# A change to a kernel

A Trainium2 kernel in raw Bass. Each change is traced through the code before it is run; then its result is given, and at the end why.

## The inputs

From the reference program:

~~~python
D_MODEL = 1024
BATCH = 1
SEQ = 512
DEPTH = 1
GRID_W = 64
CTX_LEN = 256
HG_HEADS = 4
HG_DK = 128
HG_DV = 128
HG_KEY = HG_HEADS * HG_DK
HG_VAL = HG_HEADS * HG_DV
HG_CHUNK = 64
ATT_HEADS = 8
ATT_KV_HEADS = 2
ATT_HEAD_DIM = 64
ATT_GROUPS = ATT_HEADS // ATT_KV_HEADS
ATT_Q = ATT_HEADS * ATT_HEAD_DIM
ATT_KV = ATT_KV_HEADS * ATT_HEAD_DIM
Q_BLOCK = 128
ROPE_AXIS_DIM = ATT_HEAD_DIM // 2
ROPE_THETA = 10000.0
N_EXPERTS = 16
EC_CAPACITY_FACTOR = 2
EXPERT_FF = 1024
IN_SPLITS = (HG_KEY, HG_KEY, HG_KEY, HG_VAL, HG_VAL, ATT_Q, ATT_KV, ATT_KV, D_MODEL, D_MODEL)
IN_COLS = 3 * HG_KEY + 2 * HG_VAL + ATT_Q + 2 * ATT_KV + 2 * D_MODEL
N_MOD = 6
NORM_EPS = 1e-6
HEAD_DIM = 64
N_ATTN_HEADS = 8
N_KV_GROUPS = 2
HEADS_PER_GROUP = N_ATTN_HEADS // N_KV_GROUPS
ATTN_WIDTH = N_ATTN_HEADS * HEAD_DIM
CONV_WIDTH = D_MODEL - ATTN_WIDTH
KV_WIDTH = N_KV_GROUPS * HEAD_DIM
N_BRANCH = 3
CMP_BLOCK = 32
CMP_STRIDE = 16
CMP_HIDDEN = 4 * HEAD_DIM
SEL_BLOCK = 64
WINDOW = 512
def setup_inputs(seed=0):
    out = dict(first_inputs(seed))
    for name, value in second_inputs(seed + 1).items():
        if name != "x":
            out[name + "_2"] = value
    return out
def setup_inputs(seed=0):
    import zlib
    import numpy as np
    out = dict(_drawn_inputs(seed))
    spreads = {}
    factors = {'ctx': 4.917,
     'b_mod': 3.23,
     'hg_norm_g': 3.653,
     'q_norm_g': 8.0,
     'k_norm_g': 8.0,
     'g_mix_norm_2': 3.026,
     'g_q_2': 8.0,
     'g_k_2': 8.0,
     'b_cmp1_2': 8.0,
     'b_cmp2_2': 30.916,
     'g_out_2': 4.507,
     'g_ffn_norm_2': 4.195}
    for name, (base, spread) in spreads.items():
        noise = np.random.default_rng([zlib.crc32(name.encode()), seed]).standard_normal(out[name].shape)
        drawn = base * np.exp(spread * noise) if base else spread * noise
        out[name] = __import__('jax').numpy.asarray(drawn.astype(out[name].dtype))
    for name, factor in factors.items():
        out[name] = (out[name] * factor).astype(out[name].dtype)
    return out
~~~

## The kernel

This version passes the check below. Parts that the changes do not touch are left out, as marked.

~~~python
import itertools
from contextlib import ExitStack
import numpy as np
import concourse.bass as bass
from concourse import mybir
F32 = mybir.dt.float32
F32R = mybir.dt.float32r
U8 = mybir.dt.uint8
U32 = mybir.dt.uint32
ALU = mybir.AluOpType
ACT = mybir.ActivationFunctionType
AX = mybir.AxisListType.X
NS = 8
LEVELS = [64, 32, 16, 8, 4, 2, 1]
EPS = 1e-6
# ... lines 16 to 21 stand in the diff
class Signal:
    def __init__(self, sem):
        self.sem, self.n, self.at, self.known, self.total = sem, 0, {}, False, 0
    def up(self, key=None):
        self.n += 1
        if key is not None:
            assert self.at.get(key, self.n) == self.n, key
            self.at[key] = self.n
        return 1
    def also(self, key):
        self.at[key] = self.n
    def __getitem__(self, key):
        return self.sem, self.at[key] if self.known else 1
    @property
    def last(self):
        return self.sem, self.n
    @property
    def end(self):
        return self.sem, self.total if self.known else 1
class Silent:
    def __getattr__(self, name):
        return self
    def __call__(self, *args, **kwargs):
        return self
class Area:
    def __init__(self, nc, lo, hi):
        self.nc, self.at, self.hi = nc, lo, hi
    def take(self, name, shape, dt=F32):
        words = -(-int(np.prod(shape[1:])) * mybir.dt.size(dt) // 4)
        words = -(-words // 8) * 8
        assert self.at + words <= self.hi, (name, self.at + words - self.hi)
        t = self.nc.alloc_sbuf_tensor_at(name, list(shape), dt, offset=BASE + 4 * self.at)
        self.at += words
        return t.ap()
class Ring:
    FIRST = (0, 6, 2, 0, 4, 3)
# ... lines 58 to 62 left out
        self.slots, self.value, self.before, self.free = [], [], [], {}
# ... lines 64 to 161 left out
def program(nc, d, out):
# ... lines 163 to 220 left out
    xT, sq, rinv = top.take("xT", [128, 8, 512]), top.take("sq", [128, 2, 512]), top.take("rinv", [128, 512])
# ... lines 222 to 252 left out
    rr2 = m9.take("rr2", [128, 32])
# ... lines 254 to 274 left out
    cN, rm, cT, eps = sq[:, 0, :], sq[:, 1, :], ss[:, 0:4], ss[:, 7:8]
    spare = ss[:, 6:7]
# ... lines 277 to 301 left out
    def bank(key):
        b, n = where.get(key, (0, 2))
        return PS[:, 512 * b:512 * (b + n)]
# ... lines 305 to 326 left out
    pe_sel, act_sel, dve_sel = signal("pe_sel"), signal("act_sel"), signal("dve_sel")
# ... lines 328 to 374 left out
    def pe(T):
        every, six = Banks(0, 8), Banks(0, 6)
        def turn(dst, src, k=128):
            return T.transpose(dst, src, ident[0:k, 0:k])
# ... lines 379 to 765 left out
        def router():
# ... lines 767 to 773 left out
            b = pool.take(T, "square", act_moe["rms"])
            T.wait_ge(*dve_moe["sums"])
            for i in range(4):
                mm = T.matmul(b[:, 8 * i:8 * i + 8], rinv[:, 128 * i:128 * i + 128], ones[:, 0:8], start=True, stop=True)
# ... lines 778 to 789 left out
            for n, (src, h) in enumerate(((gv, 0), (ifl, 0), (gr, 1), (ifl, 1))):
                for e2 in range(2):
                    mm = T.matmul(b[64 * e2:64 * e2 + 64, 8 * n:8 * n + 8], src, ident[0:64, 32 * h + e2:32 * h + 16:2],
# ... lines 793 to 888 left out
        def select():
            early, pool, four = Banks(0, 8), Banks(4, 8), Banks(0, 4)
            T.wait_ge(*dve_sec["qn", 1])
            for i in range(4):
                b = early.take(T, ("q2T", i), act_sel["q2T", i])
# ... lines 894 to 896 left out
            for v, src in enumerate((ksw, kww)):
                b = early.take(T, ("k2T", v), act_sel["k2T", v])
                for i in range(4):
                    mm = turn(b[:, 128 * i:128 * i + 128], src[:, i, 0:128])
                mm.then_inc(pe_sel.sem, pe_sel.up(("k2T", v)))
            b = early.take(T, "vc2", act_sel["rinv"])
            for k in range(4):
                T.wait_ge(*act_sel["vc2", k])
                T.matmul(b, ones, sq[:, k % 2, :], start=(k == 0), stop=(k == 3)) \
                    .then_inc(pe_sel.sem, pe_sel.up(("vc2", k)))
            T.wait_ge(*dve_sel["blk"])
            b = early.take(T, "hdk", act_sel["hdk"])
# ... lines 909 to 917 left out
            T.wait_ge(*act_sel["k2T", 1])
            T.wait_ge(*act_sel["dist"])
            T.wait_ge(*pool_sec["slopes"])
            def scores(m):
                i, j, v = sel_steps[m]
                nk = 128 * (i + 1)
                b = four.take(T, ("s2", m), act_sel["e", m], 2)
# ... lines 925 to 932 left out
            def compress1():
                b = pool.take(T, "hdn", act_sel["hdn"])
                T.wait_ge(*act_sel["hdk"])
# ... lines 936 to 938 left out
            def compress2():
                T.wait_ge(*act_sel["hdn"])
                for v in range(2):
                    b = pool.take(T, ("kc", v), dve_sel["kc", v])
# ... lines 943 to 947 left out
            def compress3():
                b = pool.take(T, "kcT", act_sel["kcT"])
                T.wait_ge(*dve_sel["kcn"])
                turn(b[:, 0:32], kcm[:, 0, :], 32).then_inc(pe_sel.sem, pe_sel.up("kcT"))
            def c_scores(i):
                T.wait_ge(*act_sel["kcT"])
                b = pool.take(T, ("cs", i), dve_sel["cs", i], 2)
# ... lines 955 to 960 left out
            def c_turn(i):
                b = pool.take(T, ("cpT", i), dve_sel["cpT", i], 2)
                T.wait_ge(*dve_sel["cp", i])
# ... lines 964 to 966 left out
            def turn2(m):
                i, j, v = sel_steps[m]
                T.wait_ge(*dve_sel["sc", m])
                for g in range(2):
                    b = pool.take(T, ("pT2", m, g), (dve_sel if v * g else act_sel)["pT", m, g])
# ... lines 972 to 974 left out
            def values2(m):
                i = sel_steps[m][0]
                b = pool.take(T, ("o2", i), dve_sel["mx", i])
                T.wait_ge(*dve_sel["cpT", i])
# ... lines 979 to 982 left out
                for v, vt in enumerate((ksw, kww)):
                    T.wait_ge(*act_sel["pT", m - 1 + v, 1 - v])
                    if v:
                        T.wait_ge(*dve_sel["pT", m, 1])
# ... lines 987 to 992 left out
            def square2(i):
                b = pool.take(T, ("tot2", i), dve_sel["tot", i] if i else act_sel["rms2", 0])
                T.wait_ge(*act_sel["sqa", i])
# ... lines 996 to 1002 left out
        def ffn():
# ... lines 1004 to 1006 left out
            for n, (key, *_) in enumerate(ffn_chunks):
                if key[0] == "wo2":
# ... lines 1009 to 1013 left out
                    if t == 7:
                        pool = Banks(0, 8)
                        for i in range(4):
                            for q in range(2):
                                if (i, q) == (1, 0):
                                    total3(total, 1)
                                if (i, q) == (2, 1):
                                    b = pool.take(T, "sum3", act_ffn["rinv"])
# ... lines 1022 to 1128 left out
    def load_rows(E, first, n, done):
        at = [0, 0]
        for i, (t, name, k) in enumerate(((0, "c", 8), (0, "c_ctx", 8), (0, "norm1_g", 8), (0, "norm2_g", 8),
# ... lines 1132 to 1135 left out
            src = d[name].rearrange("(r p) -> r p", p=128)
            if first <= i < first + n and name == "g_out_2":
                E.dma_start(rows[at[t]:at[t] + 4, t, :].rearrange("j (g e) -> j g e", g=2),
                            d[name][0:512].rearrange("(g j e) -> j g e", g=2, e=64)).then_inc(done, 16)
                E.dma_start(rows[at[t] + 4:at[t] + 8, t, :], src[4:8]).then_inc(done, 16)
            elif first <= i < first + n:
                E.dma_start(rows[at[t]:at[t] + k, t, :], src).then_inc(done, 16)
            at[t] += k
    def act(A):
# ... lines 1145 to 1150 left out
        def inverse_root(to, src, scale, s, key, bias=None):
            A.activation(to, src, ACT.Ln, bias=eps if bias is None else bias, scale=scale).then_inc(s.sem, s.up())
            A.wait_ge(*s.last)
            A.activation(to, to, ACT.Exp, scale=-0.5).then_inc(s.sem, s.up(key))
        def setup():
# ... lines 1156 to 1164 left out
            def root(a, z):
                A.wait_ge(*dve_in["ms", a])
                A.activation(ss[:, a:z], ss[:, a:z], ACT.Sqrt).then_inc(s.sem, s.up(("rms", a)))
            def tokens(k):
                A.wait_ge(*pe_in["hx", k])
                A.activation(hT[:, k, 256:768], bank(("hx", k)), ACT.Identity, bias=modc[:, k, 0:1],
# ... lines 1171 to 1180 left out
            root(2, 6)
# ... lines 1182 to 1187 left out
            root(0, 2)
            A.wait_ge(*dve_in["lb"])
            A.activation(lbt[:, 1:3, :], lbt[:, 1:3, :], ACT.Exp).then_inc(s.sem, s.up("lb"))
# ... lines 1191 to 1195 left out
            for k in range(8):
                A.wait_ge(*pe_in["hc", k | 1])
                b = bank(("hc", k & 6))[:, 256 * (k % 2):256 * (k % 2) + 256]
                for to, key in ((hT[:, k, 0:256], "hc"), (hSc[:, k, :], "hic")):
                    A.activation(to, b, ACT.Identity, bias=modc[:, k, 1:2], scale=A1[:, 1, k:k + 1]) \
                        .then_inc(s.sem, s.up((key, k)))
        def qkv():
            s = act_in
            def root(name, n):
                A.wait_ge(*dve_in["ms", name])
                A.activation(rr[:, 0:n], rr[:, 0:n], ACT.Sqrt).then_inc(s.sem, s.up(("rms", name)))
# ... lines 1207 to 1211 left out
            root("q", 32)
# ... lines 1213 to 1218 left out
            root("k", 12)
# ... lines 1220 to 1227 left out
        def attention():
            s = act_att
            def scores(u):
# ... lines 1231 to 1234 left out
                for g in range(2):
                    c = A.activation(pb[n % 2][:, g, 384 * kh:384 * kh + 384], bank(("s", u))[:, 512 * g:512 * g + 384], ACT.Exp,
                                     bias=st[:, n % 2, 0, kh, g:g + 1], accum_out=st[:, n % 2, 1, kh, g:g + 1])
                c.then_inc(s.sem, s.up(("e", u)))
            def scale(n):
                A.wait_ge(*dve_att["gap", n])
                A.activation(st[:, n % 2, 3], st[:, n % 2, 3], ACT.Exp).then_inc(s.sem, s.up(("gap", n)))
# ... lines 1242 to 1265 left out
        def prepare(q):
# ... lines 1267 to 1303 left out
            A.activation(LF, LF, ACT.Ln).then_inc(s.sem, s.up(("ln", q)))
# ... lines 1305 to 1315 left out
            if r == 0:
                A.wait_ge(*dve_scan["l6", q])
                A.activation(LF, LF, ACT.Exp).then_inc(s.sem, s.up(("lf", q)))
            else:
                A.wait_ge(*dve_scan["gg", q])
                A.activation(LF, GG, ACT.Exp).then_inc(s.sem, s.up(("lf", q)))
# ... lines 1322 to 1325 left out
            if r == 0:
                A.activation(qe, GG[:, :, 256:768], ACT.Exp).then_inc(s.sem, s.up(("x1", q)))
            else:
                A.wait_ge(*dve_scan["x1", q])
                A.activation(qe, qe, ACT.Exp).then_inc(s.sem, s.up(("x1", q)))
            A.activation(dec, dec, ACT.Exp).then_inc(s.sem, s.up(("dec", q)))
# ... lines 1332 to 1334 left out
        def combine(q):
            s = act_scan
            hp, r = divmod(q, 2)
            def level(l):
                if l < 7:
                    A.wait_ge(*pool_scan["x", q, l])
                    A.activation(Xs[l % 2], Xs[l % 2], ACT.Exp).then_inc(s.sem, s.up(("x", q, l)))
# ... lines 1342 to 1362 left out
        def mix():
# ... lines 1364 to 1405 left out
                        A.dma_start(xk, d["x"].rearrange("(t p) n -> p t n", p=128)).then_inc(s_x2, 16)
                else:
                    t = key[1]
                    A.wait_ge(*dve_mix["y", t])
                    if t >= 4:
                        A.wait_ge(*pe_mix["sums", 0])
                    A.activation(sqs[t % 4], xT[:, t, :], ACT.Square).then_inc(s.sem, s.up(("sqy", t)))
                    if t == 1:
                        A.wait_ge(s_fold, 16)
                        A.dma_start(fine, foldd.rearrange("x (p k) -> p x k", k=8)).then_inc(s_fold, 16)
            for h in range(2, 4):
                A.activation(sq1[:, h - 2, :], oT[:, h, :], ACT.Square).then_inc(s.sem, s.up(("sq", h)))
            copy_hi(wRg, mix_chunks, 5)
            gate(0)
            gate(1)
            gated(0)
            gate(2)
            gated(1)
            gate(3)
            copy_hi(wRg, mix_chunks, 6)
            for h in range(2, 4):
                A.wait_ge(*pe_mix["hn", h])
                inverse_root(sq1[:, h - 2, :], bank(("hn", h))[:, 0:512], 1.0 / 128, s, ("hn", h))
            copy_hi(wRg, mix_chunks, 7)
            branch_gate(0, 0)
            branch_gate(0, 1)
            gated(2)
            copy_hi(wR1, mix_chunks, 8)
            branch_gate(0, 2)
            gated(3)
            copy_hi(wR1, mix_chunks, 9)
            branch_gate(0, 3)
            for n in range(10, len(mix_chunks) + 1):
                if n < len(mix_chunks):
                    copy_hi(wR1, mix_chunks, n)
# ... lines 1441 to 1447 stand in the diff
            inverse_root(rinvc, bank("square")[:, 0:32].rearrange("p (i x) -> p i x", x=8)[:, :, 0], 1.0 / (32 * 1024), s, "rms")
            A.wait_ge(*dve_moe["lg"])
            A.activation(lgt, lgt, ACT.Exp).then_inc(s.sem, s.up("lg"))
            for i in range(4):
                for q in range(2):
                    A.wait_ge(*pe_moe["h2k", i, q])
                    A.activation(by_eight(h2k[:, i, :], q), bank(("h2k", i, q)).rearrange("t (p k) -> t k p", k=8), ACT.Copy,
                                 scale=rinvc[:, i:i + 1]).then_inc(s.sem, s.up(("h2k", i, q)))
                A.wait_ge(*s.last)
                A.dma_start(h2d[128 * i:128 * i + 128, :], h2k[:, i, :]).then_inc(s_h2, 16)
            A.dma_start(iot, d["k_iota"].rearrange("(a b) -> a b", a=2).partition_broadcast(128)).then_inc(s_iot, 16)
            A.wait_ge(*dve_moe["gv"])
            A.copy(gr, gv[:, ::-1]).then_inc(s.sem, s.up("gr"))
            A.wait_ge(s_fold, 32)
        def experts():
            s = act_moe
            def expert_in(p):
                for q in range(2):
                    A.wait_ge(*pe_moe["xe", p, q])
                    for k in range(4 * q, 4 * q + 4):
                        c = A.activation(xeT[:, k, p % 2, :], bank(("xe", p, q))[:, 128 * (k % 4):128 * (k % 4) + 128],
                                         ACT.Identity, bias=fine[:, 1, k:k + 1], scale=fine[:, 0, k:k + 1])
                        if k % 2:
                            c.then_inc(s.sem, s.up(("xeT", p, k // 2)))
                    s.also(("xe", p, q))
            expert_in(0)
            for p in range(8):
                A.wait_ge(*pe_moe["gate", p, 3])
                if p:
                    A.wait_ge(*pe_moe["hT", p - 1, 1])
                A.activation(hid, bank(("moe", "gate", p)).rearrange("t (p k) -> t k p", k=8), ACT.Sigmoid) \
                    .then_inc(s.sem, s.up(("sig", p)))
                if p < 7:
                    expert_in(p + 1)
                for hf in range(2):
# ... lines 1483 to 1494 left out
                A.activation(squares2[k % 6], xT[:, k, :], ACT.Square).then_inc(s.sem, s.up(("sq", k)))
                if k == 3:
                    A.wait_ge(*pe_moe["down", 7, 3])
                    copy_hi(wR2, sec_chunks, 0)
        def second():
            s = act_sec
            def after(key):
                name = {0: ("k", 0), 1: ("k", 1), 2: ("q", 0), 3: ("q", 1)}.get(key[1]) if key[0] == "conv" else None
                if name:
                    m = {"k": 8, "q": 16}[name[0]]
                    A.wait_ge(*dve_sec["ms", name])
                    A.activation(rr2[:, 0:m], rr2[:, 0:m], ACT.Sqrt).then_inc(s.sem, s.up(("rms", name)))
                if key[0] in ("kv", "q", "kw") and key[1] == 6:
                    if key[0] == "q":
                        A.wait_ge(*dve_sec["raw", 1])
                        for v in range(2):
                            for g in range(2):
                                src = kcv[64 * g:64 * g + 64, v, :]
                                A.dma_start(shA[0:64, 2 * v + g, :], src).then_inc(s_sh, 16)
                                A.dma_start(shA[64:128, 2 * v + g, 0:511], src[:, 1:512]).then_inc(s_sh, 16)
                        A.dma_start(wc2, d["w_cmp2_2"].rearrange("v (k p) n -> p v k n", p=128)).then_inc(s_k2, 16)
                        A.dma_start(dist, d["k_dist"]).then_inc(s_k2, 16)
                        A.dma_start(cb, d["k_cb"]).then_inc(s_k2, 16)
                        A.dma_start(cmk, d["k_cm"]).then_inc(s_k2, 16)
                    if key[0] == "kv":
                        A.wait_ge(*dve_sec["cT"])
                    for i in range(4):
                        b, sc = bank((key[0], "tile", i)), cT[:, i:i + 1]
                        A.wait_ge(*pe_mm[key, i])
                        if key[0] == "kv":
                            c = A.activation(ksw[:, i, :], b[:, 0:256], ACT.Copy, scale=sc)
                        elif key[0] == "q":
                            c = A.activation(q2[:, i, :].rearrange("p (j g e) -> p g j e", g=2, e=64),
                                             b[:, 0:512].rearrange("p (g j e) -> p g j e", g=2, e=64), ACT.Copy, scale=sc)
                        else:
# ... lines 1530 to 1535 stand in the diff
                    copy_hi(wR2, sec_chunks, n)
                if n == 2:
                    A.wait_ge(*dve_sec["rm"])
                    A.activation(rinv, bank(("sum2", 0))[:, 0:512], ACT.Ln, bias=eps, scale=1.0 / (32 * 1024)) \
                        .then_inc(s.sem, s.up("lnr"))
                    A.wait_ge(*dve_sec["total"])
                    A.activation(cN, cN, ACT.Ln).then_inc(s.sem, s.up())
                    A.wait_ge(*s.last)
                    A.activation(cN, cN, ACT.Exp, scale=-0.5).then_inc(s.sem, s.up("cN"))
                    A.activation(rinv, rinv, ACT.Exp, scale=-0.5).then_inc(s.sem, s.up("rinv"))
# ... lines 1546 to 1551 stand in the diff
                A.wait_ge(*pe_sel["q2T", i])
                A.copy(q2T[:, :, 128 * i:128 * i + 128], bank(("q2T", i)).rearrange("p (j q) -> p j q", j=4)) \
                    .then_inc(s.sem, s.up(("q2T", i)))
            for v in range(2):
                A.wait_ge(*pe_sel["k2T", v])
                A.copy(kT2[:, v, :], bank(("k2T", v))).then_inc(s.sem, s.up(("k2T", v)))
            for k in range(4):
                if k >= 2:
                    A.wait_ge(*pe_sel["vc2", k - 2])
                A.activation(sq[:, k % 2, :], vc[:, k, :], ACT.Square).then_inc(s.sem, s.up(("vc2", k)))
            A.wait_ge(s_k2, 64)
            A.copy(distR, dist).then_inc(s.sem, s.up("dist"))
            A.wait_ge(*pe_sel["vc2", 3])
            inverse_root(rinv, bank("vc2")[:, 0:512], 1.0 / 512, s, "rinv")
            A.wait_ge(*pe_sel["hdk"])
            A.copy(hdk, bank("hdk")[:, 0:256]).then_inc(s.sem, s.up("hdk"))
            def scores(m):
                nk = 128 * (sel_steps[m][0] + 1)
                if m >= 4:
                    A.wait_ge(*pe_sel["pT", m - 4, 1])
                A.wait_ge(*dve_sel["max", m])
                for g in range(2):
                    c = A.activation(p2[m % 4][:, g, 0:nk], bank(("s2", m))[:, 512 * g:512 * g + nk], ACT.Exp,
                                     bias=st2[:, m % 4, 0, g:g + 1], accum_out=st2[:, m % 4, 1, g:g + 1])
                c.then_inc(s.sem, s.up(("e", m)))
            def compress1():
                A.wait_ge(*pe_sel["hdn"])
                for hh in range(2):
                    for v in range(2):
                        o = 128 * hh + 64 * v
# ... lines 1582 to 1590 stand in the diff
            def c_exp(i):
                A.wait_ge(*dve_sel["cd", i])
                A.activation(cp[:, :, 0:31], cp[:, :, 0:31], ACT.Exp).then_inc(s.sem, s.up(("ce", i)))
            def turn2(m):
                i, j, v = sel_steps[m]
                if i < 3 and j + v == 0:
                    A.wait_ge(*pe_sel["o", i + 1])
                for g in range(2 - v):
                    A.wait_ge(*pe_sel["pT", m, g])
                    A.copy(pT2[v][:, 0:i + 1, g, j, :],
                           bank(("pT2", m, g))[:, 0:128 * i + 128].rearrange("p (c q) -> p c q", q=128)) \
                        .then_inc(s.sem, s.up(("pT", m, g)))
            def values2(m):
                i = sel_steps[m][0]
                A.wait_ge(*pe_sel["o", i])
                if i < 2:
                    A.wait_ge(*pe_sel["tot", i + 2])
                A.activation(sq[:, i % 2, :], bank(("o2", i)), ACT.Square).then_inc(s.sem, s.up(("sqa", i)))
# ... lines 1609 to 1616 stand in the diff
                    A.wait_ge(*dve_sel["conv"])
                    conv_hi((4, 5))
                    A.wait_ge(*pe_sel["pT", 29, 1])
                    copy_hi(wR3, ffn_chunks, 0)
                else:
                    conv_hi((6, 7))
                    A.wait_ge(*dve_sel["tot", 1])
                    A.activation(rinv[:, 128:512], rinv[:, 128:512], ACT.Ln).then_inc(s.sem, s.up())
                    A.wait_ge(*s.last)
                    A.activation(rinv[:, 128:512], rinv[:, 128:512], ACT.Exp, scale=-0.5).then_inc(s.sem, s.up("rinv1"))
            def conv_hi(ks):
                for k in ks:
                    A.copy(hR3[:, 0, k - 4], mixT[:, k, :]).then_inc(act_ffn.sem, act_ffn.up(("mR", k)))
            select_order(scores, compress1, compress2, compress3, lambda i: None, c_exp, lambda i: None, lambda i: None,
                         lambda i: None, drain, turn2, values2, square2)
        def ffn():
            s = act_ffn
            for n in range(len(ffn_chunks) + 1):
                if 0 < n < len(ffn_chunks):
                    copy_hi(wR3, ffn_chunks, n)
                if n == 0:
                    A.wait_ge(*dve_sel["n2"])
                    for k in range(4):
                        A.copy(hR3[:, 0, k + 4], mixT[:, k, :]).then_inc(s.sem, s.up(("mR", k)))
                    continue
                key = ffn_chunks[n - 1][0]
                if key[0] == "wo2":
                    t = key[1]
                    A.wait_ge(*dve_ffn["x4", t])
                    if t >= 4:
                        A.wait_ge(*pe_ffn["sums", 0])
                    A.activation(squares3[t % 4], xT[:, t, :], ACT.Square).then_inc(s.sem, s.up(("sq", t)))
                    A.activation(xR3[:, 0, t], xT[:, t, :], ACT.Copy, scale=colA[:, 56 + t:57 + t]) \
                        .then_inc(s.sem, s.up(("h4", t)))
                    if t == 7:
                        A.wait_ge(*dve_ffn["mR", 7])
                        for i in range(4):
                            for q in range(2):
                                if (i, q) == (2, 0):
                                    A.wait_ge(*pe_ffn["sum3"])
                                    inverse_root(rinv, bank("sum3")[:, 0:512], 1.0 / (32 * 1024), s, "rinv")
# ... lines 1658 to 1669 left out
        def head_norms():
            for h in range(2):
                yield
                A.wait_ge(*pe_scan["hn", h])
                A.activation(dg, bank(("hn", h))[:, 0:512], ACT.Ln, bias=eps, scale=1.0 / 128) \
                    .then_inc(act_scan.sem, act_scan.up(("lnh", h)))
                A.wait_ge(*act_scan.last)
                A.activation(dg, dg, ACT.Exp, scale=-0.5).then_inc(act_scan.sem, act_scan.up(("hn", h)))
# ... lines 1678 to 1735 left out
    def dve(V):
# ... lines 1737 to 1761 left out
        def setup():
            s = dve_in
            V.memset(ones, 1.0).then_inc(s.sem, s.up("ones"))
            V.memset(ss, EPS).then_inc(s.sem, s.up("eps"))
# ... lines 1766 to 1782 left out
            def norm(a, z):
                V.wait_ge(*act_in["ss", z - 1])
                V.tensor_scalar(ss[:, a:z], ss[:, a:z], 1.0 / 1024, EPS, ALU.mult, ALU.add).then_inc(s.sem, s.up(("ms", a)))
            def scale(a, z):
                V.wait_ge(*act_in["rms", a])
                V.reciprocal(ss[:, a:z], ss[:, a:z]).then_inc(s.sem, s.up())
# ... lines 1789 to 1803 left out
            def low(k):
                V.wait_ge(*dve_in["hx", k - k % 2])
                V.wait_ge(*act_in["hi", k])
                V.tensor_tensor(hS(1, k, 256, 768), hT[:, k, 256:768], hS(0, k, 256, 768).bitcast(F32), ALU.subtract) \
                    .then_inc(s.sem, s.up(("lx", k)))
            norm(2, 6)
            scale(2, 6)
            mod_rows(0)
            mod_cols(0)
            mod_rows(2)
            sub_lo(wS, first_chunks, 0)
            mod_cols(2)
            gains(0)
            tokens(0)
            low(0)
            low(1)
            tokens(2)
            mod_rows(1)
            low(2)
            low(3)
            sub_lo(wS, first_chunks, 1)
            norm(0, 2)
            scale(0, 2)
            mod_cols(1)
            mod_rows(3)
            sub_lo(wS, first_chunks, 2)
            mod_cols(3)
            gains(1)
            tokens(4)
            low(4)
            low(5)
            tokens(6)
            low(6)
            low(7)
            sub_lo(wS, first_chunks, 3)
            for k in range(8):
# ... lines 1840 to 1846 stand in the diff
            V.wait_ge(*s.last)
            V.tensor_reduce(r[0:P, 0:n], t[0:P, 0:64 * n].rearrange("p (n e) -> p n e", e=64), AX, ALU.add) \
                .then_inc(s.sem, s.up())
# ... lines 1850 to 1860 stand in the diff
            g4 = gain.unsqueeze(1).unsqueeze(1).broadcast_to([P, nt, nh, 64])
            V.tensor_tensor(src, src, g4, ALU.mult).then_inc(s.sem, s.up())
        def rotate(src, nt, nh):
            s = dve_in
            s4 = src.rearrange("p t h (a u f) -> p t (h a) u f", a=2, u=2)
            sw = tA[:, 0:64 * nt * nh].rearrange("p (t h u f) -> p t h u f", t=nt, u=2, f=16)
            V.wait_ge(*s.last)
            V.tensor_copy(sw[:, :, :, 0, :], s4[:, :, :, 1, :]).then_inc(s.sem, s.up())
            V.tensor_copy(sw[:, :, :, 1, :], s4[:, :, :, 0, :]).then_inc(s.sem, s.up())
            V.wait_ge(*s.last)
            a4 = tA[:, 0:64 * nt * nh].rearrange("p (t h e) -> p t h e", h=nh, e=64)
            V.tensor_tensor(a4, a4, rope[:, :, 1, :].unsqueeze(2).broadcast_to([128, nt, nh, 64]), ALU.mult) \
                .then_inc(s.sem, s.up())
            V.tensor_tensor(src, src, rope[:, :, 0, :].unsqueeze(2).broadcast_to([128, nt, nh, 64]), ALU.mult) \
                .then_inc(s.sem, s.up())
            V.wait_ge(*s.last)
            return a4
        def keys_and_queries():
            s = dve_in
            sub_lo(wS, first_chunks, 4)
            V.wait_ge(s_masks, 16)
            V.tensor_copy(masks, mstage).then_inc(s.sem, s.up("masks"))
            V.wait_ge(*act_in["lb"])
            V.tensor_tensor(lbt[:, 3, :], lbt[:, 1, :], lbt[:, 2, :], ALU.add).then_inc(s.sem, s.up())
            V.wait_ge(*s.last)
            V.reciprocal(lbt[:, 3, :], lbt[:, 3, :]).then_inc(s.sem, s.up())
            V.wait_ge(*s.last)
            V.tensor_tensor(lb, lbt[:, 1, :], lbt[:, 3, :], ALU.mult).then_inc(s.sem, s.up())
            V.tensor_tensor(omlb, lbt[:, 2, :], lbt[:, 3, :], ALU.mult).then_inc(s.sem, s.up())
            V.memset(reset, 1).then_inc(s.sem, s.up())
            V.wait_ge(*s.last)
            V.memset(reset[:, 0:768:128], 0).then_inc(s.sem, s.up())
            V.wait_ge(s_gb, 16 * 8)
            V.wait_ge(s_rope, 16)
            k4 = akv[:, :, :].rearrange("p t (h e) -> p t h e", e=64)
            V.wait_ge(*act_in["aq", 3])
            sub_lo(wS, first_chunks, 5)
            head_norm(s, q4, 4, 8, gb[:, 0, :], 0.125, tA, rr, ("ms", "q"), act_in["rms", "q"])
# ... lines 1899 to 1902 left out
            head_norm(s, k4, 6, 2, gb[:, 1, :], 1.0, tA, rr, ("ms", "k"), act_in["rms", "k"])
# ... lines 1904 to 1917 left out
        def attention():
# ... lines 1919 to 1924 left out
            def scale(n):
# ... lines 1926 to 1936 left out
                V.reciprocal(low[:, 1, :], low[:, 1, :]).then_inc(s.sem, s.up())
# ... lines 1938 to 2186 left out
        def router():
# ... lines 2188 to 2193 left out
            V.tensor_copy(rinv, bank("total1")[:, 0:512]).then_inc(s.sem, s.up("sums"))
# ... lines 2195 to 2198 left out
            V.wait_ge(*act_moe["rms"])
# ... lines 2200 to 2210 left out
            V.reciprocal(lst[:, 2, :], lst[:, 1, :]).then_inc(s.sem, s.up())
# ... lines 2212 to 2279 left out
        def second():
            s = dve_sec
            def norm(name, src, nt, nh, gain, scale):
                head_norm(s, src.rearrange("p t (h e) -> p t h e", e=64), nt, nh, gain, scale, tA1, rr2, ("ms", name),
                          act_sec["rms", name])
# ... lines 2285 to 2333 left out
            for n in range(1, len(sec_chunks) + 1):
                if n < len(sec_chunks):
                    sub_lo(wR2, sec_chunks, n)
                if n == 2:
# ... lines 2338 to 2343 left out
                    V.wait_ge(*act_sec["rinv"])
# ... lines 2345 to 2347 left out
                if 5 <= n < 13:
                    k = n - 5
                    V.wait_ge(*dve_moe["h3", k])
                    V.scalar_tensor_tensor(xT[:, k, :], xT[:, k, :], colA[:, 32 + k:33 + k], rinv, ALU.mult, ALU.mult) \
                        .then_inc(s.sem, s.up())
        def select():
            s = dve_sel
# ... lines 2355 to 2357 left out
            for v in range(2):
                for g in range(2):
                    source = shA[:, 2 * v + g, :].rearrange("p (i l) -> p i l", l=16)
                    for half in range(2):
                        src = source[:, half:half + 31, :].rearrange("p i (l u) -> p l u i", u=2)[:, :, 0, :]
                        pe_ = colB[:, 32 + 16 * v + 8 * half:40 + 16 * v + 8 * half]
                        V.tensor_tensor(blkT[:, 8 * half:8 * half + 8, v, g, 0:31], src,
                                        pe_.unsqueeze(2).broadcast_to([128, 8, 31]), ALU.add).then_inc(s.sem, s.up())
            V.memset(blkT[:, :, :, :, 31:32], 0.0).then_inc(s.sem, s.up("blk"))
            V.wait_ge(s_k2, 64)
            def scores(m):
                nk = 128 * (sel_steps[m][0] + 1)
                V.wait_ge(*pe_sel["s", m])
                V.tensor_reduce(st2[:, m % 4, 0, :], bank(("s2", m)).rearrange("p (g x) -> p g x", g=2)[:, :, 0:nk], AX,
                                ALU.max, negate=True).then_inc(s.sem, s.up(("max", m)))
                if m:
                    scale(m - 1)
            def scale(m):
                i, j, v = sel_steps[m]
                nk = 128 * (i + 1)
                r = st2[:, m % 4, 2, :]
                V.wait_ge(*act_sel["e", m])
                V.reciprocal(r, st2[:, m % 4, 1, :]).then_inc(s.sem, s.up())
                V.wait_ge(*s.last)
                V.tensor_tensor(r, r, gat[:, i, :].rearrange("p (g j b) -> p g j b", g=2, b=3)[:, :, j, 1 + v], ALU.mult) \
                    .then_inc(s.sem, s.up())
                V.wait_ge(*s.last)
                for g in range(2):
                    p = p2[m % 4][:, g, 0:nk]
                    V.tensor_scalar(p, p, r[:, g:g + 1], None, ALU.mult).then_inc(s.sem, s.up())
                s.also(("sc", m))
            def compress2():
                for v in range(2):
                    V.wait_ge(*pe_sel["kc", v])
                    V.tensor_tensor(kcm[:, v, :].rearrange("p (g e) -> p g e", g=2),
                                    bank(("kc", v))[0:32, 0:128].rearrange("p (g e) -> p g e", g=2),
                                    gb[0:32, 6 + v, :].unsqueeze(1).broadcast_to([32, 2, 64]), ALU.add) \
# ... lines 2395 to 2401 stand in the diff
                for c in range(4):
                    V.scalar_tensor_tensor(mixT[:, 4 + c, :], vc[:, c, :], colA[:, 52 + c:53 + c], rinv, ALU.mult,
                                           ALU.mult).then_inc(s.sem, s.up())
                s.also("conv")
            def c_scores(i):
                V.wait_ge(*pe_sel["cs", i])
                if i < 3:
                    V.wait_ge(*pe_sel["cpT", i + 1])
                V.tensor_tensor(cp.rearrange("p (g j) s -> p g j s", g=2),
                                bank(("cs", i)).rearrange("p (g j s) -> p g j s", g=2, s=32)[:, :, 0:4, :],
                                cb[:, i].rearrange("p (g j) s -> p g j s", g=2), ALU.add).then_inc(s.sem, s.up(("cs", i)))
                V.wait_ge(*s.last)
                V.tensor_reduce(cst[:, 0, :], cp[:, :, 0:31], AX, ALU.max).then_inc(s.sem, s.up())
                V.wait_ge(*s.last)
                V.tensor_tensor(cp, cp, cst[:, 0, :].unsqueeze(2).broadcast_to([128, 8, 32]), ALU.subtract) \
                    .then_inc(s.sem, s.up(("cd", i)))
            def c_norm(i):
                V.wait_ge(*act_sel["ce", i])
                V.tensor_tensor(cp, cp, cmk[:, i, :].unsqueeze(1).broadcast_to([128, 8, 32]), ALU.mult) \
                    .then_inc(s.sem, s.up())
                V.wait_ge(*s.last)
                V.tensor_reduce(cst[:, 1, :], cp[:, :, 0:31], AX, ALU.add).then_inc(s.sem, s.up())
                V.wait_ge(*s.last)
                V.tensor_scalar(cst[:, 1, :], cst[:, 1, :], 1e-30, None, ALU.max).then_inc(s.sem, s.up())
                V.wait_ge(*s.last)
                V.reciprocal(cst[:, 1, :], cst[:, 1, :]).then_inc(s.sem, s.up())
                V.wait_ge(*s.last)
                V.tensor_tensor(cst[:, 2, :], cst[:, 1, :], gat[:, i, 0:24:3], ALU.mult).then_inc(s.sem, s.up())
                V.wait_ge(*s.last)
                V.tensor_tensor(cp, cp, cst[:, 2, :].unsqueeze(2).broadcast_to([128, 8, 32]), ALU.mult) \
                    .then_inc(s.sem, s.up(("cp", i)))
            def c_put(i):
                V.wait_ge(*pe_sel["cpT", i])
                if i < 3:
                    V.wait_ge(*pe_sel["o", i + 1])
                V.tensor_copy(cpT, bank(("cpT", i))[0:32, :].rearrange("p (h q) -> p h q", h=8)) \
                    .then_inc(s.sem, s.up(("cpT", i)))
            def turn2(m):
                i, j, v = sel_steps[m]
                if m == 30:
                    scale(31)
                if v:
                    if i < 3 and j == 0:
                        V.wait_ge(*pe_sel["o", i + 1])
                    V.wait_ge(*pe_sel["pT", m, 1])
                    V.tensor_copy(pT2[1][:, 0:i + 1, 1, j, :],
                                  bank(("pT2", m, 1))[:, 0:128 * i + 128].rearrange("p (c q) -> p c q", q=128)) \
                        .then_inc(s.sem, s.up(("pT", m, 1)))
            def values2(m):
                i = sel_steps[m][0]
                if i == 0:
                    V.wait_ge(*act_sel["rinv1"])
                    V.tensor_tensor(mixT[:, 0:4, 128:512], mixT[:, 0:4, 128:512],
                                    rinv[:, 128:512].unsqueeze(1).broadcast_to([128, 4, 384]), ALU.mult).then_inc(s.sem, s.up())
                V.wait_ge(*act_sel["sqa", i])
                V.tensor_tensor(mixT[:, 0:4, 128 * i:128 * i + 128],
                                bank(("o2", i))[:, 0:512].rearrange("p (k q) -> p k q", k=4),
                                colA[:, 48:52].unsqueeze(2).broadcast_to([128, 4, 128]), ALU.mult) \
                    .then_inc(s.sem, s.up(("mx", i)))
            def square2(i):
                if i:
                    V.wait_ge(*pe_sel["tot", i])
                    V.tensor_scalar(rinv[:, 128 * i:128 * i + 128], bank(("tot2", i))[:, 0:128], 1.0 / 512, EPS, ALU.mult,
# ... lines 2465 to 2472 stand in the diff
            def drain(m):
                if m == 33:
                    sub_lo(wR3, ffn_chunks, 0)
                for k in (4, 5) if m == 32 else (6, 7):
                    V.wait_ge(*act_ffn["mR", k])
                    V.tensor_tensor(hR3[:, 1, k - 4], mixT[:, k, :], hR3[:, 0, k - 4].bitcast(F32), ALU.subtract) \
                        .then_inc(dve_ffn.sem, dve_ffn.up(("mR", k)))
            mix_conv()
            select_order(scores, lambda: None, compress2, lambda: None, c_scores, lambda i: None, c_norm, lambda i: None,
                         c_put, drain, turn2, values2, square2)
        def ffn():
            s = dve_ffn
            for n in range(len(ffn_chunks) + 1):
                if 0 < n < len(ffn_chunks):
                    sub_lo(wR3, ffn_chunks, n)
                if n == 0:
                    for k in range(4):
                        V.wait_ge(*act_ffn["mR", k])
                        V.tensor_tensor(hR3[:, 1, k + 4], mixT[:, k, :], hR3[:, 0, k + 4].bitcast(F32), ALU.subtract) \
                            .then_inc(s.sem, s.up(("mR", k)))
                    continue
                key = ffn_chunks[n - 1][0]
                if key[0] == "wo2":
                    t = key[1]
                    V.wait_ge(*pe_mm[key, 0])
                    V.tensor_tensor(xT[:, t, :], xT[:, t, :], bank(key)[:, 0:512], ALU.add).then_inc(s.sem, s.up(("x4", t)))
                    V.wait_ge(*act_ffn["h4", t])
                    V.scalar_tensor_tensor(xR3[:, 1, t], xT[:, t, :], colA[:, 56 + t:57 + t], xR3[:, 0, t].bitcast(F32),
                                           ALU.mult, ALU.subtract).then_inc(s.sem, s.up(("h4", t)))
                    if t == 7:
                        V.wait_ge(*pe_ffn["sums", 1])
                        V.tensor_copy(tmp[:, 2, :], bank("total3")[:, 0:512]).then_inc(s.sem, s.up("share"))
                        V.wait_ge(*act_ffn["rinv"])
                elif key[0] == "up":
                    r, j = key[1:]
# ... lines 2508 to 2511 left out
                    V.scalar_tensor_tensor(m, bank(key)[:, 0:512], 0.0, rinv, ALU.max, ALU.mult) \
# ... lines 2513 to 2649 left out
    def sync(S):
        S.dma_start(ident, d["k_ident"]).then_inc(s_ident, 16)
        S.dma_start(xt[:, 2:6, :], d["x"].rearrange("(t p) n -> p t n", p=128)).then_inc(s_x, 16)
        for i in W.order():
# ... lines 2654 to 2660 left out
            for ps, ks, src in sources:
                S.dma_start(W.view(name)[ps, ks, :], src).then_inc(W.ready(name)[0], 16)
# ... lines 2663 to 2733 left out
~~~

## The check

Each version is built for the chip and then run in the instruction-level simulator with its race detector on. The run must end, and the outputs must be finite and agree with the reference within bounds. A version can fail by a data race, a semaphore race, a deadlock, NaN or inf, wrong values, a read of memory that it has not written, or a refusal by the build. The simulator fills memory that was never written with NaN and refuses most reads of bytes that still belong to an earlier tile. The race detector takes semaphore waits and drains, with what follows from them, as order. Queue order serves between TensorE's matmuls and transposes, except in the row-tile case below; on another engine it does not order a compute instruction's write after an earlier compute instruction's read, whatever the distance. It also counts as data races, when nothing orders them, two engines on one PSUM bank and 32-partition quadrant, reads included; two matmuls from different row tiles of one tiling mode into one bank and quadrant; and two Pool instructions in which different Q7 cores both read or both write the same 16 partitions, the cores being counted from each operand's start partition. A wait on an engine's compute instruction covers its earlier compute instructions. Most reads of SBUF or PSUM bytes last written under another tensor's name are refused, padding included.

## Change 1, to the kernel above

~~~diff
--- before.py
+++ after.py
@@ -16,6 +16,7 @@
 BASE = 16512
 TERMS = ((0, 0), (0, 1), (1, 0))
 FILL = ((1,), (1, 1, 2), (1, 2))
+ROOTS = "natural_log_exp_and_others"
 MOD_ORDER = (0, 2, 1, 3)
 MODS = ((6, (5, 6)), (12, (7,)), (6, (8, 9, 10)), (0, (11,)))
 GATE_K = (0, 1, 2, 6, 7, 3, 4, 5)
@@ -1441,7 +1442,7 @@
                 after(mix_chunks[n - 1][0])
         def router():
             s = act_moe
-            A.activation(spare, eps, ACT.Ln).then_inc(s.sem, s.up())
+            A.preload_act_table_set(ROOTS)
             for g in (pe_mix.end, pe_mm[("wo", 7), 0], dve_mix.end, dve_lo[("wo", 7)], act_mix.end):
                 A.wait_ge(*g)
             A.wait_ge(*pe_moe["square"])
@@ -1530,6 +1531,7 @@
                             A.activation(kww[:, i, :], b[:, 0:256], ACT.Copy, scale=sc).then_inc(s.sem, s.up())
                             c = A.activation(gat[:, i, :], b[:, 256:280], ACT.Sigmoid, scale=sc)
                         c.then_inc(s.sem, s.up((key[0], i)))
+            A.preload_act_table_set(ROOTS)
             A.wait_ge(*pe_moe["sums", 1])
             for n in range(1, len(sec_chunks) + 1):
                 if n < len(sec_chunks):
@@ -1546,6 +1548,7 @@
                 after(sec_chunks[n - 1][0])
         def select():
             s = act_sel
+            A.preload_act_table_set(ROOTS)
             for g in (pe_mm[("conv", 11), 0], act_sec.end, dve_sec.end, dve_lo[("conv", 11)]):
                 A.wait_ge(*g)
             for i in range(4):
@@ -1582,9 +1585,12 @@
                         c = A.activation(hdn[:, hh, 64 * v:64 * v + 64], bank("hdn")[:, o:o + 64], ACT.Gelu_apprx_tanh,
                                          bias=colB[:, 28 + 2 * v + hh:29 + 2 * v + hh])
                 c.then_inc(s.sem, s.up("hdn"))
+                A.preload_act_table_set(ROOTS)
             def compress2():
                 A.wait_ge(*dve_sel["ms"])
-                A.activation(rr2[0:32, 0:2], rr2[0:32, 0:2], ACT.Sqrt).then_inc(s.sem, s.up("rms"))
+                A.activation(rr2[0:32, 0:2], rr2[0:32, 0:2], ACT.Ln).then_inc(s.sem, s.up())
+                A.wait_ge(*s.last)
+                A.activation(rr2[0:32, 0:2], rr2[0:32, 0:2], ACT.Exp, scale=-0.5).then_inc(s.sem, s.up("rms"))
             def compress3():
                 A.wait_ge(*pe_sel["kcT"])
                 A.copy(kcT, bank("kcT")[:, 0:32]).then_inc(s.sem, s.up("kcT"))
@@ -1609,8 +1615,7 @@
             def square2(i):
                 if i == 0:
                     A.wait_ge(*pe_sel["tot", 0])
-                    A.activation(rinv[:, 0:128], bank(("tot2", 0))[:, 0:128], ACT.Sqrt, bias=eps, scale=1.0 / 512) \
-                        .then_inc(s.sem, s.up(("rms2", 0)))
+                    inverse_root(rinv[:, 0:128], bank(("tot2", 0))[:, 0:128], 1.0 / 512, s, ("rms2", 0))
             def drain(m):
                 if m == 32:
                     A.wait_ge(*pe_sel["s", 31])
@@ -1840,7 +1845,7 @@
                 V.wait_ge(*act_in["hic", k])
                 V.tensor_tensor(hS(1, k, 0, 256), hT[:, k, 0:256], hS(0, k, 0, 256).bitcast(F32), ALU.subtract) \
                     .then_inc(s.sem, s.up(("lc", k)))
-        def head_norm(s, src, nt, nh, gain, scale, t, r, name, act, P=128):
+        def head_norm(s, src, nt, nh, gain, scale, t, r, name, act, P=128, root=True):
             n = nt * nh
             V.tensor_tensor(t[0:P, 0:64 * n].rearrange("p (t h e) -> p t h e", h=nh, e=64), src, src, ALU.mult) \
                 .then_inc(s.sem, s.up())
@@ -1850,11 +1855,12 @@
             V.wait_ge(*s.last)
             V.tensor_scalar(r[0:P, 0:n], r[0:P, 0:n], 1.0 / 64, EPS, ALU.mult, ALU.add).then_inc(s.sem, s.up(name))
             V.wait_ge(*act)
-            V.reciprocal(r[0:P, 0:n], r[0:P, 0:n]).then_inc(s.sem, s.up())
+            if root:
+                V.reciprocal(r[0:P, 0:n], r[0:P, 0:n]).then_inc(s.sem, s.up())
+                V.wait_ge(*s.last)
             if scale != 1.0:
+                V.tensor_scalar(r[0:P, 0:n], r[0:P, 0:n], scale, None, ALU.mult).then_inc(s.sem, s.up())
                 V.wait_ge(*s.last)
-                V.tensor_scalar(r[0:P, 0:n], r[0:P, 0:n], scale, None, ALU.mult).then_inc(s.sem, s.up())
-            V.wait_ge(*s.last)
             r4 = r[0:P, 0:n].rearrange("p (t h) -> p t h", h=nh).unsqueeze(3).broadcast_to([P, nt, nh, 64])
             V.tensor_tensor(src, src, r4, ALU.mult).then_inc(s.sem, s.up())
             V.wait_ge(*s.last)
@@ -2395,7 +2401,7 @@
                         .then_inc(s.sem, s.up(("kc", v)))
                 V.wait_ge(*s.last)
                 head_norm(s, kcm[:, 0, :].rearrange("p (t h e) -> p t h e", t=1, e=64), 1, 2, gb[0:32, 3, :], 1.0, tA2,
-                          rr2, "ms", act_sel["rms"], 32)
+                          rr2, "ms", act_sel["rms"], 32, root=False)
                 s.also("kcn")
             def mix_conv():
                 V.wait_ge(*act_sel["rinv"])
@@ -2465,8 +2471,6 @@
                                     ALU.add).then_inc(s.sem, s.up(("tot", i)))
                 else:
                     V.wait_ge(*act_sel["rms2", 0])
-                    V.reciprocal(rinv[:, 0:128], rinv[:, 0:128]).then_inc(s.sem, s.up())
-                    V.wait_ge(*s.last)
                     V.tensor_tensor(mixT[:, 0:4, 0:128], mixT[:, 0:4, 0:128],
                                     rinv[:, 0:128].unsqueeze(1).broadcast_to([128, 4, 128]), ALU.mult) \
                         .then_inc(s.sem, s.up("n2"))
~~~

### Trace

**Step 1. The hunks.**
- Constant: `ROOTS` names the table set holding ln and exp.
- ACT `router`: a dummy `Ln` into `spare`, with its increment of `act_moe`, becomes a table preload.
- ACT `second`, `select` and `compress1` each gain a preload.
- ACT `compress2`: `Sqrt` on `rr2[0:32, 0:2]` becomes `Ln`, a wait, and `Exp` at scale -0.5; key `"rms"` moves to the `Exp`.
- ACT `square2(0)`: `Sqrt` from bank `("tot2", 0)` into `rinv[:, 0:128]` becomes `inverse_root`, key `("rms2", 0)`.
- DVE `head_norm`: gains `root=True`; the reciprocal is conditional and the waits are rearranged.
- DVE `compress2`: passes `root=False`.
- DVE `square2(0)`: the reciprocal on `rinv[:, 0:128]` and the `V.wait_ge(*s.last)` after it go.

**Step 2. Removed dummy and counts.** Does anything wait on the dropped increment? It had no key, and waits name keys whose numbers come from `self.at`, or use `end` or `last`, so the numbers shift together. The first `act_moe` key in `router` is now set by `inverse_root(rinvc, ..., "rms")`: `Ln` takes n, `Exp` n+1, and `s.last` is read after the `Ln`. `spare` loses its writer here; no printed line reads it.

**Step 3. Preloads.** They name no tensor and carry no increment. Can the wrong table be active afterwards? `Sigmoid`, `Sqrt` and `Gelu_apprx_tanh` still occur between them. The Trainium skill says (ScalarE: Activation LUTs) that the back end places a load before every activation that needs one, and that `natural_log_exp_and_others` holds both exp and ln. The signature of `preload_act_table_set` is not printed, so nothing is built on it.

**Step 4. ACT `compress2`.** `A.wait_ge(*dve_sel["ms"])` orders the DVE write of `rr2` before the `Ln`. Then `s.up()` and `A.wait_ge(*s.last)` order `Ln` before the in-place `Exp`. The input is mean square plus 1e-6, which is positive, so exp(-0.5 ln x) is the inverse root. All 32 partitions and 2 columns are covered. DVE waits for `act_sel["rms"]`, now set by the `Exp`. Sound.

**Step 5. `head_norm`, three cases.**
- Queries, scale 0.125, root true: reciprocal, wait, `tensor_scalar`, wait, multiply. Same order as before.
- Keys, scale 1.0, root true: reciprocal, wait, multiply.
- `kcm`, scale 1.0, root false: `V.wait_ge(*act)` and then `src * r4` directly. Is the earlier DVE read of `src` finished before `src` is overwritten? The square increments and `V.wait_ge(*s.last)` stands before the reduce. Is `r` ready? The `act` wait covers the `Exp`. Are the `kcm` writes from the bias add ordered? A `V.wait_ge(*s.last)` precedes the call. No hole. The result is neither inverted twice nor left uninverted.

**Step 6. ACT `square2(0)`.** `A.wait_ge(*pe_sel["tot", 0])` precedes the call. `Ln` reads the PSUM bank with `bias=eps`, scale 1/512, and `Exp` works in SBUF. PE frees the bank at `act_sel["rms2", 0]`, now the `Exp`, which is later than the bank read. `rinv[:, 0:128]` is first written at the same point as before, behind the same waits. The value is now already the inverse root, which matches the dropped reciprocal.

**Step 7. DVE `square2(0)`: what did the removed wait cover?** The old order was wait `rms2`, reciprocal, `V.wait_ge(*s.last)`, then
`V.tensor_tensor(mixT[:, 0:4, 0:128], mixT[:, 0:4, 0:128], rinv...)`.
The `s.last` wait covered the reciprocal and every earlier DVE instruction. One of those is in `values2` for i = 0:
`V.tensor_tensor(mixT[:, 0:4, 128 * i:128 * i + 128], bank(("o2", i))..., ALU.mult).then_inc(s.sem, s.up(("mx", i)))`.
With i = 0 it writes `mixT[:, 0:4, 0:128]`, exactly what the next multiply reads and overwrites. The new order is `("mx", 0)` write, `V.wait_ge(*act_sel["rms2", 0])`, multiply. No printed DVE line waits on `("mx", 0)` between them.

**Step 8. Does the `rms2` wait imply `("mx", 0)` by another path?** `rms2` on ACT follows `pe_sel["tot", 0]`. PE's `square2(0)` waits for `act_sel["sqa", 0]`. ACT's `sqa` waits for `pe_sel["o", 0]`. DVE's `mx` write itself waits for `sqa`, so it runs beside PE's total and ACT's `Ln` and `Exp`; neither branch includes the other. Could the bank take supply it? `("o2", 0)` is released by `dve_sel["mx", 0]`, so only a later holder of that bank waits for it. `pool` is `Banks(4, 8)`, four banks, and `("tot2", 0)` is taken while `("o2", 0)` is in use, so rotation should give it another bank. The `Banks` class and lines 996 to 1002 are left out; the printed PE lines show no `mx` wait before the total.

**Step 9. Could other DVE work between the two supply the wait?** `values2` at i = 0 waits for `act_sel["rinv1"]`, made in ACT's `drain(33)`. DVE's `drain` waits are on `act_ffn["mR", k]`, which come from ACT copies that depend on `dve_sel["conv"]`, earlier than `mx, 0`. `select_order` is not printed, but these waits carry no `mx` order whichever side of `values2` they fall.

**Step 10. Does queue order suffice?** The Trainium skill (VectorE: DVE Perf Modes) states that the DRAIN does not make a same-engine read-after-write safe and that a semaphore is needed. The check takes waits and drains as order, with queue order serving only between TensorE instructions. For i = 1 to 3, the multiply over columns 128:512 is behind `rinv1`, which ACT issues after `dve_sel["tot", 1]`, a DVE increment later than those `mx` writes. Only i = 0 is left open.

**Step 11. Weighing.** Values, counts, tables and bank release hold. The one fault is the unordered pair on `mixT[:, 0:4, 0:128]`: write `("mx", 0)` against the read and write under `("n2")`. It rests on missing order and appears on every schedule unless an unseen PE line waits for `mx`. The forecast is that the race detector reports it.

Verdict before the run: it fails with a data race (chance of passing: 13 in 100).

### Result

The version failed with a data race.

~~~text
RaceCondition: Single-core race (core 0)
READ(mixT_147) without proper synchronization with prior op WRITE(mixT_147) which is DVE instruction #1117, but this READ is only synchronized with DVE instructions through #1112.
Prior Instruction I-12423 : DVE TensorTensor wait:S[act_sel]>=108 out=[dt.float32@mixT_147_set:[[4096, 128], [512, 4], [1, 128]]] in=[dt.float32@PS_set+3072:[[4096, 128], [1, 512]], dt.float32@colA_53_set+48:[[128, 128], [1, 4], [0, 128]]] op=AluOpType.mult  update:S[dve_sel]++1
Current Instruction I-12425 : DVE TensorTensor wait:S[act_sel]>=110 out=[dt.float32@mixT_147_set:[[4096, 128], [512, 4], [1, 128]]] in=[dt.float32@mixT_147_set:[[4096, 128], [512, 4], [1, 128]], dt.float32@rinv_126_set:[[512, 128], [0, 4], [1, 128]]] op=AluOpType.mult  update:S[dve_sel]++1
~~~

## Trying a fix

Step 7 found this fault. I-12423 is the `("mx", 0)` write in `values2`, DVE #1117, and I-12425 the `"n2"` multiply on the same `mixT` columns, ordered only through #1112. Its wait, `act_sel` at 110, cannot cover #1117. The multiply needs a DVE wait.

~~~diff
--- before.py
+++ after.py
@@ -2471,4 +2471,5 @@
                                     ALU.add).then_inc(s.sem, s.up(("tot", i)))
                 else:
+                    V.wait_ge(*s.last)
                     V.wait_ge(*act_sel["rms2", 0])
                     V.tensor_tensor(mixT[:, 0:4, 0:128], mixT[:, 0:4, 0:128],
~~~

In DVE `select`, `s` is `dve_sel`, so `s.last` includes the increment of the `("mx", 0)` write and orders it before the multiply. The awaited instructions are earlier on DVE and do not depend on this multiply, so no deadlock arises. No count or space changes. The dropped reciprocal stays dropped. The remaining risk is a second race, hidden by this one, in the left-out code that follows; the other edited sites keep their waits. Chance of passing: 93 in 100.

The patched version passed the check.

The run confirms that ordering the `("mx", 0)` write before the `"n2"` multiply ends the race; it does not prove the preloads or the `root=False` path singly, and the patched version was not run on a chip. The patch cures the fault. `s.last` names the newest `dve_sel` increment, so the wait reaches that write and what precedes it. The multiply needs both waits. That the other edited sites keep their waits was too broad: with `root=False`, `head_norm` also skips the `V.wait_ge(*s.last)` that stood before its multiply by `r4`. There the wait before the reduce covers the square's read of `src`, and `V.wait_ge(*act)` covers `r`, so no order is lost.

## Why change 1 failed

The check's rule decides: on VectorE only a wait or a drain orders a read after an earlier write. Before the change, the `V.wait_ge(*s.last)` after the reciprocal protected the pair. On a chip, the PE total and two activations may give the write time to land, but nothing guarantees it: `values2` at i = 0 issues another multiply just before that write. Whether harm follows is unclear.

The trace in hindsight. Step 7 decided it by asking what the deleted `V.wait_ge(*s.last)` had covered; steps 8 and 10 closed the detour through PE and ACT and the appeal to queue order, and these three hold. Steps 8 and 9 leaned on the omitted `Banks` class, PE lines 996 to 1002 and `select_order`, and step 9 passed over the `sub_lo` call in DVE's `drain(33)`, whose body is left out; the race report shows that no hidden path ordered the pair. The table preloads, on which step 3 built nothing, and the `root=False` path, which step 5 found sound, stand in the patched version.

To carry over. When a wait such as `wait_ge(*s.last)` is removed, alone or with the instruction before it, list the earlier reads and writes that it covered and check that each later access that conflicts with one of them is still ordered after it, by another wait or a drain or by what follows from them. A wait on another engine's instruction serves only if that instruction is itself ordered after the earlier access; one on a parallel branch is not.
